# A change to a kernel

A Trainium2 kernel in raw Bass. Each change is traced through the code before it is run; then its result is given, and at the end why.

## The inputs

From the reference program:

~~~python
D_MODEL = 1024
BATCH = 1
SEQ = 128
DEPTH = 1
DEC_BATCH = 1
DEC_SEQ = 2048
PAST_LEN = 256
GRID_W = 64
MIX_POOL = D_MODEL // 2
POOL_WINDOWS = (2, 4, 8, 16)
N_POOL_GROUPS = len(POOL_WINDOWS)
POOL_GROUP_CH = MIX_POOL // N_POOL_GROUPS
SSD_INNER = D_MODEL - MIX_POOL
SSD_HEAD_DIM = 64
SSD_HEADS = SSD_INNER // SSD_HEAD_DIM
SSD_GROUPS = 2
SSD_STATE = 128
CONV_K = 5
CHUNK = 128
CONV_DIM = SSD_INNER + 2 * SSD_GROUPS * SSD_STATE
D_IN_PROJ = MIX_POOL + SSD_INNER + CONV_DIM + 2 * SSD_HEADS
N_EXPERTS = 16
EXPERT_FF = D_MODEL
CAPACITY_FACTOR = 2
N_MOD = 6
POS_BASE = 10000.0
EPS = 1e-6
kernel_name = 'hybrid_pool_ssd_ec_diffusion_step'
~~~

The reference program's inputs, by name, type and shape:

~~~text
x_prompt: float32 [1, 128, 1024]
x_sample: float32 [1, 2048, 1024]
state_ssm_fwd: float32 [1, 1, 8, 64, 128]
state_ssm_bwd: float32 [1, 1, 8, 64, 128]
c: float32 [1, 1024]
c_ctx: float32 [1024]
norm_mix_g: float32 [1, 1024]
w_ada: float32 [1, 1024, 6144]
b_ada: float32 [1, 6144]
w_in: float32 [1, 1024, 2064]
pool_w: float32 [1, 4, 128, 128]
pool_scale: float32 [1, 512]
conv_w: float32 [1, 5, 1024]
conv_b: float32 [1, 1024]
a_log_fwd: float32 [1, 8]
a_log_bwd: float32 [1, 8]
dt_bias_fwd: float32 [1, 8]
dt_bias_bwd: float32 [1, 8]
d_skip: float32 [1, 8]
ssm_norm_g: float32 [1, 512]
w_out: float32 [1, 1024, 1024]
norm_ffn_g: float32 [1, 1024]
w_router: float32 [1, 1024, 16]
w_gate: float32 [1, 16, 1024, 1024]
w_up: float32 [1, 16, 1024, 1024]
w_down: float32 [1, 16, 1024, 1024]
final_norm_g: float32 [1024]
~~~

## The kernel

This version passes the check below. Parts that the changes do not touch are left out, as marked.

~~~python
from contextlib import ExitStack
import numpy as np
import concourse.bass as bass
from concourse import mybir
F32 = mybir.dt.float32
F32R = mybir.dt.float32r
BF16 = mybir.dt.bfloat16
I32 = mybir.dt.int32
U32 = mybir.dt.uint32
ALU = mybir.AluOpType
ACT = mybir.ActivationFunctionType
AX_X = mybir.AxisListType.X
P = 128
D = 1024
KD = D // P
CTX, LAT = 128, 2048
T = CTX + LAT
NT = T // P
# ... lines 19 to 21 left out
H, HD, NS = 8, 64, 128
HH = 2 * H
# ... lines 24 to 27 left out
PAD = 8
UW = PAD + CTX + PAD + LAT + PAD
U_CTX, U_LAT = PAD, PAD + CTX + PAD
U_END = UW - PAD
# ... lines 32 to 92 left out
    def sb(self, name, shape, dt=F32):
        return self.ctx.enter_context(self.nc.sbuf_tensor(f"{self.stage}_{name}", shape, dt))
# ... lines 95 to 146 left out
def steady_group(j, m):
    return 4 * NM + NM * j + m
def bank_of(s):
    r = s - 4 * NM
    if 0 <= r < NM * Z_AT:
        return (5, 6, 7, 0)[r % 4]
    return 5 + s % 3 if r < 0 else (7, 6)[r % 2]
def bank_before(s):
    for r in range(s - 1, -1, -1):
        if bank_of(r) == bank_of(s):
            return r
    return None
def early_order():
    events, turned = [], NSTART
    for m in range(NM):
        while turned < NT and turned <= CHUNK_LAST[m] + (1 if m else 0):
            events.append(("turn", turned))
            turned += 1
        for q in range(4):
            events.append(("product", m, q))
            if q == 2:
                events.append(("dt_turn", m))
            if m + 1 < NM and turned < NT and turned <= CHUNK_LAST[m + 1] + 1:
                events.append(("turn", turned))
                turned += 1
    return events
def half_event(part, i):
    return NSTART * part + i + 1
def tile_event(i):
    return half_event(1, i) if i < NSTART else i + NSTART + 1
def turned_event(i):
    return i + 1 if i < 2 else i + 2
def slot_in(i, kk):
    return (kk, 4 + kk - 2)[kk // 2] if i < NSTART and kk < 4 else (2 + kk - 4, kk)[kk // 6] if i < NSTART else kk
def front(nc, g, io):
    with ExitStack() as ctx:
        k = Kit(nc, ctx, "front")
        bada, scond = k.sb("bada", [P, MOD_T]), k.sb("scond", [P, KD, STRIP])
        sel_dt = k.sb("sel_dt", [2 * HH, HH])
        stat = k.sb("stat", [P, 2, 4])
        sel = stat[:, :, 3]
        def shared(name, shape):
            with ExitStack() as short:
                return Kit(nc, short, "shared").sb(name, shape)
        whalf = None
        whi, wraw, wlo = [], [], []
        for buf in range(3):
            if buf == 2:
                whalf = shared("whalf", [P, KD // 2, 512])
                with ExitStack() as short:
                    kb = Kit(nc, short, "back")
                    xw, bt, st = kb.sb("xw", [P, 2, 512]), kb.sb("bt", [P, 2, 256]), kb.sb("st", [P, 4, NS])
            whi.append(k.sb(f"whi{buf}", [P, KD, P], F32R))
            wraw.append(shared(f"wraw{buf}", [P, KD, P]))
            wlo.append(k.sb(f"wlo{buf}", [P, KD, P], F32R))
        dtraw = shared("dtraw", [P, KD, 2 * HH])
        dtw = k.sb("dtw", [P, KD, 2 * HH], F32R)
        u = k.sb("u", [P, 2, UW])
        zst = k.sb("zst", [P, 512])
        with ExitStack() as early:
            ke = Kit(nc, early, "early")
            xin, xn = ke.sb("xin", [P, 2, D]), ke.sb("xn", [P, 2, D])
            prow, pcol = ke.sb("prow", [P, 2, 512]), ke.sb("pcol", [P, 512])
            pack, packb = ke.sb("pack", [NCOL, P]), ke.sb("packb", [MOD_T, P])
            row, ones_row = ke.sb("row", [1, NROW]), ke.sb("ones_row", [1, P])
            wa_slots = ke.sb("wa", [P, NB_FIRST, KD, 512])
            mod_row = ke.sb("mod_row", [P, NB_FIRST, 512])
        with ExitStack() as short:
            kb = Kit(nc, short, "back")
            hb, xb, tmp = kb.sb("hb", [P, NB_H, 512]), kb.sb("xb", [P, NB_X, 6, P]), kb.sb("tmp", [P, 512])
        acc = k.sb("acc", [P, 2, UW])
        g.kept_at = nc.sbuf_base
        g.dec, g.nacum, g.v_acum, g.wend = (k.sb(n, [P, NT, HH]) for n in ("dec", "nacum", "v_acum", "wend"))
        k.sb("gap", [P, 5632 - UW * 2 - 4 * NT * HH])
        hhi = k.sb("hhi", [P, KD, T], F32R)
        ht = shared("ht", [P, KD, T])
        hlo = k.sb("hlo", [P, KD, T], F32R)
        ps = k.ps("ps", [P, 8, 512])
        ps_t = [ps[:, 2 * b:2 * b + 2, :].rearrange("p a (k n) -> p (a k) n", n=P) for b in range(2)]
        ps_cols, ps_bada, ps_row = ps[:, 2, 0:NCOL], ps[:, 2, 128:128 + MOD_T], ps[:, 2, 256:256 + NROW]
        ps_dt = ps[:, 4, 0:NT * HH]
        ps_block, ps_mod = ps[:, 4, :], ps[:, 3, 0:8].rearrange("p (m w) -> p m w", w=2)
        ps_sums = [ps[:, 1, o:o + NT * H].rearrange("p (i h) -> p i h", h=H) for o in (0, 256)]
        ps_tot = ps[:, 2, 0:NT * HH].rearrange("p (i h) -> p i h", h=HH)
        ps_x, ps_b, ps_s = ps[:, 1:3, :], (ps[:, 0, 0:256], ps[:, 5, 0:256]), ps[:, 3:5, :]
        def sems(*names):
            return [k.sem(n) for n in names]
        vectors_loaded, consts_made, ones_made, turned, cols_copied, cond_ready, sel_made = sems(
            "vectors_loaded", "consts_made", "ones_made", "turned", "cols_copied", "cond_ready", "sel_made")
        wa_loaded = k.sems("wa_loaded", NB_FIRST)
        block_done, block_copied, mod_turned, mod_chain = sems("block_done", "block_copied", "mod_turned", "mod_chain")
        x_loaded, pos_loaded, pcol_loaded = k.sems("x_loaded", 2), k.sems("pos_loaded", 2), k.sem("pcol_loaded")
        xs_stored = k.dma_sems("xs_stored", 2)
        row_added = k.sem("row_added")
        pos_added, ssq_done, std_done, rstd_done, xn_done, xt_done = sems(
            "pos_added", "ssq_done", "std_done", "rstd_done", "xn_done", "xt_done")
        ht_act, ht_dve, hi_done, lo_done = sems("ht_act", "ht_dve", "hi_done", "lo_done")
        dtw_loaded, w_loaded = k.sem("dtw_loaded"), k.sems("w_loaded", 3)
        whi_done, wlo_done = k.sems("whi_done", 4), k.sems("wlo_done", 4)
        macro_done, u_done, dt_turned, dt_copied = sems("macro_done", "u_done", "dt_turned", "dt_copied")
        z_stored = k.dma_sem("z_stored")
        pads_zero, conv_chain, conv_done, silu_done = sems("pads_zero", "conv_chain", "conv_done", "silu_done")
        acc_stored, u_stored = k.dma_sems("acc_stored", 2), k.dma_sems("u_stored", 2)
        pool_chain, p_done = sems("pool_chain", "p_done")
        half_loaded, half_done, row_copied, row_turned, mod_added = sems(
            "half_loaded", "half_done", "row_copied", "row_turned", "mod_added")
        z_back, z_silu = sems("z_back", "z_silu")
        rate_chain, rate_act, sums_done = sems("rate_chain", "rate_act", "sums_done")
        V_MAG, V_RATE, V_SUMS = 2, 18, 21
        A_EXP, A_LN, A_DECAYS = 2, 3, 5
        st_loaded, st_turned, st_copied, xb_loaded = k.sem("st_loaded"), k.sem("st_turned"), k.sem("st_copied"), k.sems("xb_loaded", NB_X)
        xb_turned, xw_done, bt_done, bs_done, bh_chain, bh_done = sems(
            "xb_turned", "xw_done", "bt_done", "bs_done", "bh_chain", "bh_done")
        hb_stored = k.dma_sems("hb_stored", NB_H)
        g.back_stored = [(hb_stored[b], 16 * len(range(b, N_BACK + 1, NB_H))) for b in range(NB_H)]
        late_stored, z3_stored = k.dma_sem("late_stored"), k.dma_sem("z3_stored")
        w_in = io["w_in"][0].rearrange("(k p) n -> p k n", p=P)
        w_ada = io["w_ada"][0].rearrange("(k p) n -> p k n", p=P)
        mixed = io["mixed"]
        x_lat, x_ctx = io["x_sample"][0], io["x_prompt"][0]
        vecs = [
            (pack[C_LAT:C_LAT + 8, :], io["c"][0].rearrange("(r p) -> r p", p=P)),
            (pack[C_CTX:C_CTX + 8, :], io["c_ctx"].rearrange("(r p) -> r p", p=P)),
            (pack[G_MIX:G_MIX + 8, :], io["norm_mix_g"][0].rearrange("(r p) -> r p", p=P)),
            (pack[G_FFN:G_FFN + 8, :], io["norm_ffn_g"][0].rearrange("(r p) -> r p", p=P)),
            (pack[G_FIN:G_FIN + 8, :], io["final_norm_g"].rearrange("(r p) -> r p", p=P)),
            (pack[G_SSM:G_SSM + 4, :], io["ssm_norm_g"][0].rearrange("(r p) -> r p", p=P)),
            (pack[S_POOL:S_POOL + 4, :], io["pool_scale"][0].rearrange("(r p) -> r p", p=P)),
            (pack[B_CONV:B_CONV + 8, :], io["conv_b"][0].rearrange("(r p) -> r p", p=P)),
            (pack[W_CONV:W_CONV + 40, :], io["conv_w"][0].rearrange("k (r p) -> (k r) p", p=P)),
            (packb[:, :], io["b_ada"][0].rearrange("(r p) -> r p", p=P)),
            (row[:, 0:8], io["dt_bias_fwd"]), (row[:, 8:16], io["dt_bias_bwd"]),
            (row[:, 16:24], io["a_log_fwd"]), (row[:, 24:32], io["a_log_bwd"]),
            (row[:, 32:40], io["d_skip"]), (row[:, 40:104], io["edge_inv"]),
        ]
        order = early_order()
        NHALF = 2 * (NB - NB_FIRST)
        def wa(n):
            return wa_slots[:, BLOCK_SLOT[n], :, :]
        block = ctx.enter_context(nc.Block())
        def w_buffer(j):
            return j % 2
        def w_count(j):
            return 2 + j // 2
        @block.sync
        def _(sp):
            for dst_v, src in vecs:
# ... lines 294 to 328 left out
            sp.dma_start(dtraw[:, :, HH:2 * HH], w_in[:, :, 2048:2048 + HH]).then_inc(dtw_loaded, 16)
# ... lines 330 to 396 left out
        def _(pool):
# ... lines 398 to 409 left out
            for b in range(2):
                for lo, hi in ((0, U_CTX), (U_CTX + CTX, U_LAT), (U_END, UW)):
# ... lines 412 to 458 left out
        def _(pe):
# ... lines 460 to 473 left out
            def group(s, m, buf):
# ... lines 475 to 479 left out
                if buf is None:
                    for kk in range(KD):
                        for q, h in enumerate((hhi, hlo)):
                            mm = pe.matmul(ps[0:2 * HH, out, 0:n], dtw[:, kk, :], h[:, kk, t0:t0 + n],
                                           start=(kk == 0 and q == 0), stop=(kk == KD - 1 and q == 1))
                else:
                    for kk in range(KD):
                        for q, (wt, h) in enumerate(((whi, hhi), (whi, hlo), (wlo, hhi))):
# ... lines 488 to 490 left out
            def dt_turn(m):
                pe.wait_ge(sel_made, 2)
                pe.wait_ge(u_done, early_group(m, 0) + 1)
                for q in range(CHUNK_TILES[m]):
                    i = CHUNKS[m][0] // P + q
                    mm = pe.matmul(ps_dt[:, HH * i:HH * i + HH], zst[0:2 * HH, P * q:P * q + P], sel_dt[:, :],
                                   start=True, stop=True)
                mm.then_inc(dt_turned, 1)
            def mod_half(h):
# ... lines 500 to 502 left out
                elif h % 2 == 0:
# ... lines 504 to 525 left out
            def block_product(n):
                pe.wait_ge(wa_loaded[n], 16)
                for kk in range(KD):
                    strip = slice(STRIP * (kk % 4), STRIP * (kk % 4) + STRIP)
# ... lines 530 to 549 left out
            for what, *at in order:
                if what == "turn":
                    turn(at[0])
                elif what == "dt_turn":
                    dt_turn(at[0])
                else:
# ... lines 556 to 558 left out
                    if m == 0:
                        pe.wait_ge(wlo_done[q - 1 if q else 3], 1)
# ... lines 561 to 563 left out
            def sums():
                pe.wait_ge(rate_chain, V_RATE)
                pe.matmul(ps_sums[0], g.tri_le[:, :], g.dec[:, :, 0:H], start=True, stop=True)
                pe.matmul(ps_sums[1], g.tri_ge[:, :], g.dec[:, :, H:HH], start=True, stop=True)
# ... lines 568 to 601 left out
            for j, (kind, n) in enumerate(STEADY):
                pe.wait_ge(wlo_done[w_buffer(j)], w_count(j))
# ... lines 604 to 619 left out
        def _(act):
# ... lines 621 to 643 left out
            def split_part(part, i):
                b, v = i % 2, 0 if i == 0 else 1
                cols, parts = slice(P * i, P * i + P), slice(4 * part, 4 * part + 4)
# ... lines 647 to 656 left out
            def split_x(i):
                b, v = i % 2, 0 if i == 0 else 1
                cols = slice(P * i, P * i + P)
# ... lines 660 to 667 left out
            def split_w(buf, nth):
                act.wait_ge(w_loaded[buf], 16 * nth)
                act.activation(whi[buf][:, :, :], wraw[buf][:, :, :], ACT.Copy).then_inc(whi_done[buf], 1)
# ... lines 671 to 675 left out
            def early_out(m, q):
                s, n = early_group(m, q), CHUNKS[m][1]
                if q == 0:
# ... lines 679 to 681 left out
                    act.activation(zst[0:2 * HH, 0:n], ps[0:2 * HH, bank_of(s), 0:n], ACT.Copy).then_inc(u_done, 1)
                elif q == 3:
# ... lines 684 to 711 left out
            act.activation(dtw[:, :, 0:HH], dtraw[:, :, HH:2 * HH], ACT.Copy).then_inc(whi_done[3], 1)
# ... lines 713 to 718 left out
            for what, *at in order:
# ... lines 720 to 729 left out
                elif what == "product":
# ... lines 731 to 747 left out
            def rate_exp():
                act.activation(g.rows[:, R_ALOG:R_ALOG + HH], g.rows[:, R_ALOG:R_ALOG + HH], ACT.Exp).then_inc(rate_act, 1)
# ... lines 750 to 772 left out
            for j, (kind, n) in enumerate(STEADY):
# ... lines 774 to 781 left out
                elif j < POOL_AT + 2:
                    act.wait_ge(conv_done, j + 1)
                elif j < Z_AT + 2:
# ... lines 785 to 803 left out
                elif j == 1:
                    rate_log()
                elif j == 3:
                    rate_decays()
        @block.vector
        def _(dve):
# ... lines 810 to 812 left out
            dve.tensor_tensor(sel_dt[:, :], g.ident[0:2 * HH, 0:HH], g.ident[0:2 * HH, HH:2 * HH], ALU.add).then_inc(sel_made, 1)
# ... lines 814 to 826 left out
            def modulate_part(part, i):
                b, v = i % 2, 0 if i == 0 else 1
                cols = slice(P * i, P * i + P)
# ... lines 830 to 834 left out
            def low_part(part, i):
                cols, parts = slice(P * i, P * i + P), slice(4 * part, 4 * part + 4)
                dve.wait_ge(hi_done, half_event(part, i))
                dve.tensor_tensor(hlo[:, parts, cols], ht[:, parts, cols], hhi[:, parts, cols].bitcast(F32), ALU.subtract
                                  ).then_inc(lo_done, 1)
            def add_blocks(part):
# ... lines 841 to 846 left out
                kks = slice(4 * part, 4 * part + 4)
# ... lines 848 to 853 left out
            def modulate(i):
                b, v = i % 2, 0 if i == 0 else 1
                cols = slice(P * i, P * i + P)
# ... lines 857 to 861 left out
            def low(i):
                cols = slice(P * i, P * i + P)
                dve.wait_ge(hi_done, tile_event(i))
                dve.tensor_tensor(hlo[:, :, cols], ht[:, :, cols], hhi[:, :, cols].bitcast(F32), ALU.subtract
                                  ).then_inc(lo_done, 1)
            def split_w(buf, nth):
                dve.wait_ge(whi_done[buf], nth)
                dve.tensor_tensor(wlo[buf][:, :, :], wraw[buf][:, :, :], whi[buf][:, :, :].bitcast(F32),
                                  ALU.subtract).then_inc(wlo_done[buf], 1)
# ... lines 871 to 889 left out
            dve.wait_ge(whi_done[3], 1)
            dve.tensor_tensor(dtw[:, :, HH:2 * HH], dtraw[:, :, HH:2 * HH], dtw[:, :, 0:HH].bitcast(F32),
                              ALU.subtract).then_inc(wlo_done[3], 1)
# ... lines 893 to 930 left out
            def pooling(x):
# ... lines 932 to 944 left out
                link(dve.tensor_tensor(acc[:, 0, 1:UW], u[:, b, 0:UW - 1], u[:, b, 1:UW], ALU.add))
                while 2 * half < win:
# ... lines 947 to 949 left out
                    link(dve.tensor_tensor(acc[:, 1 - q, lo:UW - lo + 1], acc[:, q, lo - s:UW - lo + 1 - s],
                                           acc[:, q, lo + s:UW - lo + 1 + s], ALU.add))
# ... lines 952 to 954 left out
                link(dve.scalar_tensor_tensor(out[:, U_CTX:U_END], sums[:, U_CTX:U_END], 1.0 / win,
                                              u[:, b, U_CTX:U_END], ALU.mult, ALU.subtract))
                for first, stride, e in ((U_CTX, U_LAT - U_CTX, 0), (U_CTX + CTX - 8, U_END - U_CTX - CTX, 8)):
                    inv = g.rows[:, R_EDGE + 16 * p + e:R_EDGE + 16 * p + e + 8]
                    for seq in range(2):
                        o = first + seq * stride
                        link(dve.tensor_tensor(out[:, o:o + 8], sums[:, o:o + 8], inv, ALU.mult))
                        link(dve.tensor_tensor(out[:, o:o + 8], out[:, o:o + 8], u[:, b, o:o + 8], ALU.subtract))
# ... lines 963 to 975 left out
            def rate_start():
                dve.wait_ge(dt_copied, 1)
                bias = g.rows[:, R_DTB:R_DTB + HH].unsqueeze(1).broadcast_to([P, NT, HH])
# ... lines 979 to 981 left out
            def rate_softplus():
# ... lines 983 to 992 left out
                aexp = g.rows[:, R_ALOG:R_ALOG + HH].unsqueeze(1).broadcast_to([P, NT, HH])
                rate(dve.scalar_tensor_tensor(g.dec[:, :, :], v[:, :, :], -1.0, aexp, ALU.mult, ALU.mult), V_RATE)
            def rate_sums():
# ... lines 996 to 998 left out
                rate(dve.tensor_copy(g.v_acum[:, :, H:HH], ps_sums[1]))
                rate(dve.tensor_tensor(g.nacum[:, :, :], g.nacum[:, :, :], g.v_acum[:, :, :], ALU.subtract))
                rate(dve.tensor_tensor(g.wend[:, :, :], ps_tot, g.v_acum[:, :, :], ALU.subtract), V_SUMS)
# ... lines 1002 to 1004 left out
            def weigh(n):
# ... lines 1006 to 1008 left out
                w = g.wend[:, 16 - n, H:HH]
                dve.tensor_tensor(heads(xw[:, n % 2, :]), heads(ps_x[:, n % 2, :]), per_head(w), ALU.mult).then_inc(xw_done, 1)
            def carry(n):
# ... lines 1012 to 1016 left out
                dec = g.dec[:, 16 - n, H:HH]
# ... lines 1018 to 1035 left out
            for j, (kind, n) in enumerate(STEADY):
# ... lines 1037 to 1042 left out
                elif kind == "pool":
# ... lines 1044 to 1046 left out
                elif j == 2:
                    rate_sums()
                elif j == 4:
# ... lines 1050 to 1059 left out
N3 = 3 * HH
# ... lines 1061 to 1066 left out
def load_z(sp, g, io, i):
    b, cols = i % 2, slice(P * i, P * i + P)
    sp.dma_start(g.mz[:, b, :, :], io["mixed"][4:16, :, cols].rearrange("s p t -> p s t")).then_inc(g.mz_loaded[b], 16)
def load_rest(sp, g, io, i):
    b, cols = i % 2, slice(P * i, P * i + P)
    sp.dma_start(g.mp[:, b, :, :], io["mixed"][0:4, :, cols].rearrange("s p t -> p s t")).then_inc(g.mp_loaded[b], 16)
    sp.dma_start(g.xs[:, b, :], io["resid"][cols, :]).then_inc(g.xs_loaded[b], 16)
def prelude(nc, g, io):
    with ExitStack() as ctx:
        k = Kit(nc, ctx, "prelude")
        st = k.sb("st", [P, 4, NS])
        stack, rest = k.sb("stack", [P, NT, N3], BF16), k.sb("rest", [P, NT, HH])
        poolw, pick_col = k.sb("poolw", [P, 4, P]), k.sb("pick_col", [P, HH])
# ... lines 1080 to 1100 left out
        def _(pool):
# ... lines 1102 to 1116 left out
            last = slice(BARS + N_BAR, P)
# ... lines 1118 to 1179 left out
        def _(dve):
            for n in range(5):
                v = g.v_acum
                at = stack[:, :, HH * (n // 2):HH * (n // 2) + HH]
# ... lines 1184 to 1188 left out
                else:
                    ins = dve.tensor_tensor(rest[:, :, :], src[:, :, :], at, ALU.subtract)
                ins.then_inc(stack_chain, 1)
            dve.tensor_reduce(pick_col[:, :], g.ident[:, 0:N3].rearrange("p (n h) -> p h n", h=HH), AX_X, ALU.add
# ... lines 1193 to 1197 left out
            dve.tensor_copy(g.pick[0:BARS, :, :], pick_col[0:BARS, :].unsqueeze(2).broadcast_to([BARS, HH, P]))
# ... lines 1199 to 1203 left out
def mixer(nc, g, io):
    with ExitStack() as ctx:
# ... lines 1206 to 1247 left out
        def cols(i):
            return slice(P * i, P * i + P)
# ... lines 1250 to 1266 left out
        def fold_at(f):
            return f // 2, slice(512 * (f % 2), 512 * (f % 2) + 512)
# ... lines 1269 to 1296 left out
        def _(pool):
# ... lines 1298 to 1314 left out
            for kk in range(4, 6):
                pool.wait_ge(S["wo_hi"], kk - 3)
                pool.tensor_tensor(g.wolo[:, kk, :], g.wraw[:, kk, :], g.wohi[:, kk, :].bitcast(F32), ALU.subtract
# ... lines 1318 to 1335 left out
        def _(pe):
            def decay_rows(i, quads):
                for q in quads:
# ... lines 1339 to 1345 left out
                    elif i:
# ... lines 1347 to 1425 left out
            def project(i, half):
# ... lines 1427 to 1430 left out
                elif half == 0:
# ... lines 1432 to 1442 left out
                elif i == END - 1:
                    pe.wait_ge(S["xa_done"], i)
                elif i:
# ... lines 1446 to 1457 left out
            def fold(f):
                if f == 0:
                    pe.wait_ge(g.wo_loaded[0], 32)
                elif f == 2:
                    pe.wait_ge(S["xt_done"], 1)
                elif f == 4:
                    pe.wait_ge(g.wo_loaded[1], 32)
                elif f == FOLDS:
                    pe.wait_ge(S["so_out"], 2)
                elif f == 7:
# ... lines 1468 to 1484 left out
            def turn_rows(i, part):
# ... lines 1486 to 1489 left out
                elif i < END - 2:
# ... lines 1491 to 1577 left out
        def _(act):
# ... lines 1579 to 1616 left out
            def high(i):
# ... lines 1618 to 1627 left out
                elif i:
# ... lines 1629 to 1700 left out
        def _(dve):
            def weigh_x(i):
# ... lines 1703 to 1707 left out
                if i == 0:
                    dve.tensor_tensor(heads(xe[:, 1, :]), heads(xt[:, :]), per_head(g.wend[:, i, H:HH]), ALU.mult
# ... lines 1710 to 1735 left out
            def combine(i):
# ... lines 1737 to 1745 left out
                link(dve.tensor_tensor(heads(y3[:, :]), heads(b1[:, :]), per_head(g.eacum[:, i, H:HH]), ALU.mult))
# ... lines 1747 to 1757 left out
            def plain_low(kk):
                dve.wait_ge(S["wo_hi"], kk - 3)
                dve.tensor_tensor(g.wolo[:, kk, :], g.wraw[:, kk, :], g.wohi[:, kk, :].bitcast(F32), ALU.subtract
# ... lines 1761 to 1771 left out
            def low(i):
                hi, lo = parts_of(i)
                dve.wait_ge(S["mhi_done"], i + 1)
                dve.tensor_tensor(lo[:, 0:4, :], mp[:, i % 2, :, :], hi[:, 0:4, :].bitcast(F32), ALU.subtract)
                dve.tensor_tensor(lo[:, 4:8, :], my[:, :, :], hi[:, 4:8, :].bitcast(F32), ALU.subtract
# ... lines 1777 to 1787 left out
            def last_residual(half):
                b, n = END % 2, slice(512 * half, 512 * half + 512)
# ... lines 1790 to 1815 left out
            def fold_low(f):
                p, c = fold_at(f)
                dve.wait_ge(S["fold_hi"], f + 1)
                dve.tensor_tensor(g.wolo[:, p, c], fold_bank[f], g.wohi[:, p, c].bitcast(F32), ALU.subtract).then_inc(S["low_made"], 1)
# ... lines 1820 to 1877 left out
NC = 2 ** STEP - 1
# ... lines 1879 to 1887 left out
def selection(nc, g, io):
    assert CAP_C == 16
    with ExitStack() as ctx:
        k = Kit(nc, ctx, "selection")
        thr, after = k.sb("thr", [P, 1], I32), k.sb("after", [P, 1], I32)
        bits = k.sb("bits", [P, NTOP, NC], I32)
        ahead, cand = k.sb("ahead", [P, NC], I32), k.sb("cand", [P, NC], I32)
        keep, cnt, digit = k.sb("keep", [P, NC]), k.sb("cnt", [P, NC], BF16), k.sb("digit", [P, 1])
        times, shares, steps = k.sb("times", [P, NC]), k.sb("shares", [P, 2 * NLOW]), k.sb("steps", [P, 2 * NLOW])
        gap, ahead_f, cand_f = k.sb("gap", [P, 1]), k.sb("ahead_f", [P, NC]), k.sb("cand_f", [P, NC])
# ... lines 1898 to 1939 left out
        lat = slice(1, NT)
        block = ctx.enter_context(nc.Block())
        @block.sync
        def _(sp):
            for sem, value in g.rows_stored:
                sp.wait_ge(sem, value)
            for c in range(RAW):
                w = io[("w_gate", "w_up")[c % 2]][0].rearrange("e (k p) f -> e p k f", p=P)
                sp.dma_start(g.raw[:, c, :, :], w[0, :, :, CH * (c // 2):CH * (c // 2) + CH]).then_inc(g.w_loaded[c], 16)
        @block.gpsimd
        def _(pool):
# ... lines 1951 to 1979 left out
            split_gate(pool.tensor_tensor(rest[:, :, :], g.aff[:, :, :], gate[0], ALU.subtract), 2)
            split_gate(pool.tensor_copy(gate[1], rest[:, :, :]), 3)
            split_gate(pool.tensor_tensor(rest[:, :, :], rest[:, :, :], gate[1], ALU.subtract), 4)
# ... lines 1983 to 1990 left out
            step(pool.tensor_tensor(d_c, ranks_eq, need_c[:, :], ALU.subtract), C_RANKS_OUT + 2)
# ... lines 1992 to 1999 left out
            step(pool.tensor_tensor(apart_c[:, :, :], g.slots[:, 0:CAP_C].unsqueeze(1).broadcast_to([P, NE, CAP_C]),
                                    g.pos[:, 0, :].unsqueeze(2).broadcast_to([P, NE, CAP_C]), ALU.subtract), C_RANKS_OUT + 11)
# ... lines 2002 to 2008 left out
        def _(act):
# ... lines 2010 to 2017 left out
            def copy_half(row, half):
                dst = g.gm_rows[:, row, :] if row < 2 else g.fg
                cols = slice(512 * half, 512 * half + 512)
# ... lines 2021 to 2109 left out
        def _(dve):
# ... lines 2111 to 2116 left out
            dve.tensor_tensor(soft[:, :, :], g.aff[:, :, :], per_token(most[:, :]), ALU.subtract).then_inc(shifted, 1)
# ... lines 2118 to 2163 left out
            for n in range(NTOP):
# ... lines 2165 to 2168 left out
                if n + 1 < NTOP:
                    link(dve.tensor_tensor(ahead[:, :], thr[:, :].broadcast_to([P, NC]), bits[:, n + 1, :], ALU.bitwise_or))
# ... lines 2171 to 2175 left out
                if n + 1 < NTOP:
                    mark(dve.scalar_tensor_tensor(cand[:, :], every, float(1 << low), ahead[:, :], ALU.mult, ALU.add))
# ... lines 2178 to 2180 left out
            dve.tensor_scalar(over[:, :], affT[:, :], start, None, ALU.subtract)
            link(dve.tensor_scalar(after[:, :], thr[:, :], float(1 << (BITS - STEP * NTOP)), None, ALU.add))
            keep_upper(over[:, :])
            link(dve.tensor_tensor(gap[:, :], after[:, :].bitcast(F32), start, ALU.subtract))
            link(dve.tensor_scalar(steps[:, :], shares[:, :], gap[:, :], None, ALU.mult))
            for part in range(2):
# ... lines 2187 to 2202 left out
                if part == 0:
                    link(dve.tensor_scalar(over[:, :], affT[:, :], base[:, 0:1], None, ALU.subtract))
# ... lines 2205 to 2213 left out
            link(dve.tensor_tensor(need[:, :], cap[:, :], ps_cnt[:, :], ALU.subtract))
# ... lines 2215 to 2224 left out
CH = 256
NCH = 12
RAW, RING = 3, 4
# ... lines 2228 to 2242 left out
def experts(nc, g, io):
    with ExitStack() as ctx:
        k = Kit(nc, ctx, "experts")
        raw, w_loaded = g.raw, g.w_loaded
        whi, wlo = k.sb("whi", [P, RING, KD, CH], F32R), k.sb("wlo", [P, RING, KD, CH], F32R)
# ... lines 2248 to 2274 left out
        x_last = raw[:, 0, :, :].rearrange("p (a k) c -> p a (k c)", a=2)
        x_ctx = raw[:, 1, 0:KD // 2, :].rearrange("p k c -> p (k c)")
        lump = raw[:, 1, KD // 2:KD, :].rearrange("p (n k) c -> p n (k c)", n=2)
        gated = raw[:, 2, :, :].rearrange("p (h k) c -> p h (k c)", h=2)
        settled = k.sem("settled")
        whi_done, wlo_done = k.sem("whi_done"), k.sem("wlo_done")
# ... lines 2281 to 2321 left out
        RAW_END = 16 * NE * NCH // RAW
        AHEAD = [(3,), (4, 5), (6, 7), (8, 9), (10, 11), (12,), (13,), (14,)]
        @block.sync
        def _(sp):
            sp.nop().then_inc(settled, 1)
            def body(e, first, left):
                for c in range(NCH):
                    if first and c < RAW:
                        continue
                    w, col = (wd, c - 8) if c >= 8 else ((wg, wu)[c % 2], c // 2)
                    hold(sp, settled, (wlo_done, e * NCH + (c - RAW + 1)))
                    src = w[bass.ds(e, 1), :, :, CH * col:CH * col + CH].rearrange("o p k f -> (o p) k f")
                    sp.dma_start(raw[:, c % RAW, :, :], src).then_inc(w_loaded[c % RAW], 16)
            loops(body, sp)
            sp.wait_ge(wlo_done, NE * NCH)
# ... lines 2337 to 2341 left out
        def _(pool):
# ... lines 2343 to 2402 left out
            pool.wait_ge(wlo_done, LAST * NCH + 10)
# ... lines 2404 to 2429 left out
        def _(pe):
# ... lines 2431 to 2439 left out
            def bank_free(turn):
# ... lines 2441 to 2443 left out
                elif old >= KD:
# ... lines 2445 to 2475 left out
            def last_rows(n):
# ... lines 2477 to 2480 left out
                elif n == 1:
# ... lines 2482 to 2504 left out
            def product(dst, c, m, rhi, rlo, hidden_from=None, by_halves=False):
                cols = slice(P * m, P * m + P)
                for kk in range(KD):
# ... lines 2508 to 2511 left out
                    for q, (w, r) in enumerate(((whi, rhi), (whi, rlo), (wlo, rhi))):
                        mm = pe.matmul(dst, w[:, c % RING, kk, cols], r[:, kk, :], start=(kk == 0 and q == 0),
# ... lines 2514 to 2516 left out
            def body(e, first, left):
# ... lines 2518 to 2521 left out
                for ft in range(KD):
                    for kind in range(2):
                        c = 2 * (ft // 2) + kind
                        bank = (2 * ft + kind) % 4
                        if ft < 2:
                            if not first:
                                pe.wait_ge(yt_done, e * 8 + (2 * ft + kind - 3))
                        else:
                            pe.wait_ge((silu_done, hid_done)[kind], e * 8 + (ft - 1))
                        if ft % 2 == 0:
                            pe.wait_ge(wlo_done, e * NCH + (c + 1))
                        product(ps_r[:, bank, 0:ROWS], c, ft % 2, xhi, xlo, by_halves=first and ft == 0 and kind == 0)
                    if not first and ft < 4:
                        rows_out(e - 1, ft)
                    if left > 0:
                        rows_in(e + 1, ft)
                for dt in range(KD):
# ... lines 2539 to 2544 left out
                    if dt % 2 == 0:
                        pe.wait_ge(wlo_done, e * NCH + (8 + dt // 2 + 1))
# ... lines 2547 to 2572 left out
        def free_after(e, c):
            n = c - RING
            base = 0
            if n < 0:
                n, base = n + NCH, -24
# ... lines 2578 to 2580 left out
        def _(act):
            def split(e, c, first):
                if c >= NCH:
                    e, c, first = e + 1, c - NCH, False
                act.wait_ge(w_loaded[c % RAW], e * (16 * NCH // RAW) + (16 * (c // RAW) + 16))
                if not (first and c < RING):
                    act.wait_ge(ring_done, free_after(e, c))
                act.activation(whi[:, c % RING, :, :], raw[:, c % RAW, :, :], ACT.Copy).then_inc(whi_done, 1)
# ... lines 2589 to 2597 left out
            def keep_half(half):
                act.wait_ge(yt_done, NE * 8 - 4 + 4 * half)
                kk = slice(4 * half, 4 * half + 4)
                act.activation(kept_c[:, kk, NE - 1, :], yt[:, kk, CAP_L:ROWS], ACT.Copy).then_inc(ctx_kept, 1)
            def gate_context(n):
                h, half = n // 2, n % 2
                act.wait_ge(ctx_turned, C_OUT[n])
                if n == 0:
                    act.wait_ge(wlo_done, NE * NCH)
# ... lines 2607 to 2647 left out
            def start_high(half):
                act.wait_ge(xf_act, 2 * half + 2)
                act.wait_ge(xf_dve, 2 * half + 2)
                kk = slice(4 * half, 4 * half + 4)
# ... lines 2652 to 2657 left out
                               ).then_inc(xhi_done, 1)
            def body(e, first, left):
                for ft in range(KD):
                    act.wait_ge(ring_done, e * 24 + (2 * ft + 1))
                    if not (first and ft < 2):
                        act.wait_ge(hid_done, e * 8 + (ft - 1))
                    act.activation(sg[:, ft % 2, :], ps_r[:, (2 * ft) % 4, 0:ROWS], ACT.Silu).then_inc(silu_done, 1)
                    ahead = AHEAD[ft // 2]
                    if ft % 2 < len(ahead):
                        split(e, ahead[ft % 2], first)
                    act.wait_ge(hid_done, e * 8 + (ft + 1))
                    act.activation(hhi[:, ft, :], hid[:, ft % 2, :], ACT.Copy).then_inc(hhi_done, 1)
                    if left > 0 and ft % 2 == 0:
                        rows_in(e + 1, ft)
                    if not first and ft == 1:
                        keep_context(e - 1)
                    square_beside(e, ft)
                for dt in range(KD):
                    if left == 0 and 3 <= dt < 6:
                        gate_context(dt - 3)
                    if left == 0 and dt == 6:
                        square_last(0)
                        square_last(1)
                    act.wait_ge(ring_done, e * 24 + (17 + dt))
                    if dt == 0 and not first:
                        act.wait_ge(outt_done, e * 4)
                        act.wait_ge(ctx_kept, e)
                    act.activation(yt[:, dt, :], ps_r[:, dt % 4, 0:ROWS], ACT.Copy).then_inc(yt_done, 1)
                    ahead = AHEAD[4 + dt // 2]
                    if dt % 2 < len(ahead) and not (left == 0 and ahead[dt % 2] >= NCH):
                        split(e, ahead[dt % 2], first)
                    if dt == 2 and left > 0:
                        rows_high(e + 1)
                    square_beside(e, KD + dt)
                    if left == 0 and dt == 3:
                        keep_half(0)
            for kk in range(0, 6, 2):
                context_in(kk)
            split(0, 0, True)
            split(0, 1, True)
            context_in(6)
            context_high(0)
            split(0, 2, True)
            rows_in(0, 0)
            rows_in(0, 2)
            start_high(0)
            rows_in(0, 4)
            rows_in(0, 6)
            start_high(1)
            loops(body, act)
            keep_half(1)
            square_before()
            square_context(0)
            gate_context(3)
            square_last(2)
            square_last(3)
            act.wait_ge(ctx_chain, C_SSQ)
            spread_of(F_LAST, 2)
            square_context(1)
            act.wait_ge(ctx_chain, C_SSQ_CTX)
            spread_of(F_CTX, 1)
        @block.vector
        def _(dve):
            hots = Chain(dve, hot_chain)
            idxs = Chain(dve, idx_chain)
            outs = Chain(dve, out_idx)
            def split(e, c):
                if c >= NCH:
                    e, c = e + 1, c - NCH
                dve.wait_ge(whi_done, e * NCH + (c + 1))
                dve.tensor_tensor(wlo[:, c % RING, :, :], raw[:, c % RAW, :, :], whi[:, c % RING, :, :].bitcast(F32),
                                  ALU.subtract).then_inc(wlo_done, 1)
            def one_hot(e):
                hots.start(e)
                if not first_tiles(e, 1):
                    dve.wait_ge(comp_done, e)
                dve.tensor_copy(val_e[:, :, :], g.vals[:, 1:NT, bass.ds(e, 1), :].rearrange("p t o v -> p t (o v)"))
                hots.link(dve.tensor_copy(pos_e[:, :], g.pos[:, 1:NT, bass.ds(e, 1)].rearrange("p t o -> p (t o)")))
                for t in range(NT - 1):
                    ins = dve.tensor_scalar(onehot[:, t, :], g.slots[:, :], pos_e[:, t:t + 1], None, ALU.is_equal)
                ins.then_inc(hot_done, 1)
                hots.end(e)
            def indices(e):
                idxs.start(e)
                if not first_tiles(e, 1):
                    dve.wait_ge(gathered, e * 32)
                    move(1, 0)
                dve.wait_ge(comp_done, e + 1)
                idxs.link(dve.tensor_copy(got[:, :, 0:NV], ps_i[:, :, 0:NV]))
                dve.scalar_tensor_tensor(idx[0][:, :], got[:, :, 0], float(P), got[:, :, 1], ALU.mult, ALU.add
                                         ).then_inc(idx_done, 1)
                idxs.link(dve.tensor_tensor(gate[0][:, :], got[:, :, 3], got[:, :, 4], ALU.add))
                dve.tensor_tensor(gate[0][:, :], gate[0][:, :], got[:, :, 2], ALU.add)
                idxs.end(e)
            def move(to, frm):
                dve.tensor_copy(idx[to][:, :], idx[frm][:, :])
                idxs.link(dve.tensor_copy(gate[to][:, :], gate[frm][:, :]))
            def take_out(e):
                outs.start(e)
                if not first_tiles(e, 1):
                    dve.wait_ge(added, e * 32)
                dve.tensor_copy(idx[2][:, :], idx[1][:, :])
                outs.link(dve.tensor_copy(gate[2][:, :], gate[1][:, :]))
                outs.end(e)
            def rows_in(e, kk):
                dve.wait_ge(xin_done, e * 8 + (kk + 1))
                src = start_bank(KD + kk) if first_tiles(e, 1) else ps_x[:, 1, :]
                dve.tensor_scalar(xf[:, kk, :], src[:, 0:CAP_L], g.scale_m[:, kk, 1:2],
                                  g.mod[:, SH_M + kk, 1:2], ALU.mult, ALU.add).then_inc(xf_dve, 1)
            def rows_low(e):
                dve.wait_ge(xhi_done, e + START)
                dve.tensor_tensor(xlo[:, :, 0:CAP_L], xf[:, :, :], xhi[:, :, 0:CAP_L].bitcast(F32), ALU.subtract)
                context_low(e).then_inc(xlo_done, 1)
            def start_low(half):
                dve.wait_ge(xhi_done, half + 2)
                kk = slice(4 * half, 4 * half + 4)
                ins = dve.tensor_tensor(xlo[:, kk, 0:CAP_L], xf[:, kk, :], xhi[:, kk, 0:CAP_L].bitcast(F32), ALU.subtract)
                ins.then_inc(xlo_done, 1)
            def context_low(e):
                return dve.tensor_tensor(xlo[:, :, CAP_L:ROWS], kept_c[:, :, bass.ds(e, 1), :].rearrange("p k o c -> p k (o c)"),
                                         xhi[:, :, CAP_L:ROWS].bitcast(F32), ALU.subtract)
            def rows_out(e, f, last=False):
                a, half = f // 2, f % 2
                cols = slice(512 * half, 512 * half + 512)
                dve.wait_ge(outt_done, e * 4 + (f + 1))
                if last and half == 0:
                    bulk_wait(dve, a, True)
                dve.scalar_tensor_tensor(yo[:, a, cols], ps_o[:, :], gate[2][:, a:a + 1], g.gm_rows[:, 1, cols],
                                         ALU.mult, ALU.mult).then_inc(yo_done, 1)
            steps = [0]
            def step(ins, reached=None):
                steps[0] += 1
                ins.then_inc(ctx_chain, 1)
                dve.wait_ge(ctx_chain, steps[0])
                assert reached in (None, steps[0])
            def gate_context():
                step(dve.memset(mask_c[:, :, :], 0.0))
                step(dve.tensor_reduce(owner[:, :], g.ident[:, :].rearrange("p (e c) -> p e c", c=CAP_C), AX_X, ALU.add))
                dve.tensor_copy(mask_c[:, 0, 0:NE // 2], owner[:, :])
                step(dve.tensor_copy(mask_c[:, 1, NE // 2:NE], owner[:, :]))
                step(dve.tensor_tensor(share_c[:, :, :], got_c[:, :, :, 3], got_c[:, :, :, 4], ALU.add))
                step(dve.tensor_tensor(share_c[:, :, :], share_c[:, :, :], got_c[:, :, :, 2], ALU.add))
                step(dve.tensor_tensor(share_c[:, :, :], share_c[:, :, :], mask_c[:, :, :], ALU.mult))
                step(dve.tensor_reduce(gate_c[:, :], share_c[:, :, :], AX_X, ALU.add))
                for h in range(2):
                    step(dve.tensor_scalar(token_c[:, h, :], g.slots[:, 0:P], got_c[:, h, 0, 1:2], None, ALU.is_equal))
            def context_in(kk):
                dve.wait_ge(ctx_turned, kk + 1)
                step(dve.tensor_scalar(kept_c[:, kk, :, :].rearrange("p e c -> p (e c)"), start_bank(kk)[:, 0:NE * CAP_C],
                                       g.scale_m[:, kk, 0:1], g.mod[:, SH_M + kk, 0:1], ALU.mult, ALU.add),
                     kk // 2 + 1)
            def scale_rows(rows, at, stage):
                dve.wait_ge(std_done, stage)
                std, root = (fst[:, at:at + len(rows), n] for n in (1, 2))
                step(dve.reciprocal(root, std))
                for n, ap in enumerate(rows):
                    dve.scalar_tensor_tensor(ap, ap, root[:, n:n + 1], g.fg[:, :], ALU.mult, ALU.mult).then_inc(norm_done, 1)
            def scale_bulk(i):
                for q, (lo, hi) in enumerate(GROUPS):
                    if i == lo:
                        dve.wait_ge(std_done, q + 1)
                        dve.reciprocal(fst[:, lo:hi, 2], fst[:, lo:hi, 1]).then_inc(root_chain, 1)
                        dve.wait_ge(root_chain, q + 1)
                rows = bulk_rows(i)
                dve.scalar_tensor_tensor(rows, rows, fst[:, i, 2:3], g.fg[:, :], ALU.mult, ALU.mult).then_inc(norm_done, 1)
            def scale_beside(e, step):
                for i in beside(SCALES, e, step):
                    scale_bulk(i)
            def last_indices():
                dve.tensor_scalar(idx_y[:, 0, :], idx[2][:, :], -float(CTX), None, ALU.add)
                step(dve.tensor_scalar(idx_y[:, 1, :], idx[1][:, :], -float(CTX), None, ALU.add), C_SAVED)
            def last_rows(n):
                a, half = HALVES[n]
                cols = slice(512 * half, 512 * half + 512)
                turn = n if n < 2 else 3 - n
                dve.wait_ge(outt_done, LAST * 4 + n + 1)
                step(dve.scalar_tensor_tensor(lump[:, turn, :], last_bank(n), gate[1][:, a:a + 1], g.gm_rows[:, 1, cols], ALU.mult, ALU.mult))
                if n == 0:
                    dve.wait_ge(gathered, G_LAST)
                dve.tensor_tensor(x_last[:, a, cols], x_last[:, a, cols], lump[:, turn, :], ALU.add).then_inc(last_added, 1)
            def last_context(half):
                cols = slice(512 * half, 512 * half + 512)
                dve.wait_ge(ctx_turned, C_SUM[half])
                if half == 0:
                    dve.wait_ge(w_loaded[1], RAW_END + 16)
                step(dve.tensor_tensor(lump[:, half, :], ps_r[:, 1 + half, :], g.gm_rows[:, 0, cols], ALU.mult))
                dve.tensor_tensor(x_ctx[:, cols], x_ctx[:, cols], lump[:, half, :], ALU.add).then_inc(last_added, 1)
            def scale_before():
                scale_rows([xg[:, a, :] for a in range(2)], F_BEFORE, S_BEFORE)
            def join_squares(at, n, reached):
                step(dve.tensor_tensor(fst[:, at:at + n, 0], fst[:, at:at + n, 0], fst[:, at:at + n, 5], ALU.add), reached)
            def finish():
                last_context(0)
                last_rows(2)
                scale_before()
                last_rows(3)
                dve.wait_ge(sq_done, F_BEFORE + 7)
                join_squares(F_LAST, 2, C_SSQ)
                scale_rows([x_last[:, 0, :], x_last[:, 1, :]], F_LAST, S_LAST)
                last_context(1)
                dve.wait_ge(sq_done, F_BEFORE + 8)
                join_squares(F_CTX, 1, C_SSQ_CTX)
                scale_rows([x_ctx], F_CTX, S_CTX)
            def body(e, first, left):
                for ft in range(KD):
                    ahead = AHEAD[ft // 2]
                    if ft % 2 < len(ahead):
                        split(e, ahead[ft % 2])
                    dve.wait_ge(ring_done, e * 24 + (2 * ft + 2))
                    dve.wait_ge(silu_done, e * 8 + (ft + 1))
                    dve.tensor_tensor(hid[:, ft % 2, :], sg[:, ft % 2, :], ps_r[:, (2 * ft + 1) % 4, 0:ROWS], ALU.mult
                                      ).then_inc(hid_done, 1)
                    dve.wait_ge(hhi_done, e * 8 + (ft + 1))
                    dve.tensor_tensor(hlo[:, ft, :], hid[:, ft % 2, :], hhi[:, ft, :].bitcast(F32), ALU.subtract
                                      ).then_inc(hlo_done, 1)
                    if not first and ft < 4:
                        rows_out(e - 1, ft, left == 0)
                    if left > 0 and ft % 2 == 1:
                        rows_in(e + 1, ft)
                    if left == 0 and ft == 0:
                        last_indices()
                    scale_beside(e, ft)
                for s in range(4, 8):
                    for c in AHEAD[s]:
                        if not (left == 0 and c >= NCH):
                            split(e, c)
                        if left == 0 and c == 10:
                            scale_bulk(12)
                            scale_bulk(13)
                    for dt in (2 * s - 8, 2 * s - 7):
                        scale_beside(e, KD + dt)
                        if left == 0 and 4 <= dt < 6:
                            last_rows(dt - 4)
                    if s == 4 and left > 0:
                        take_out(e)
                        if left > 1:
                            one_hot(e + 2)
                    if s == 5 and left > 0:
                        rows_low(e + 1)
                    if s == 6 and left > 1:
                        indices(e + 2)
                if left == 1:
                    idxs.start(NE)
                    dve.wait_ge(gathered, NE * 32)
                    move(1, 0)
            one_hot(0)
            indices(0)
            for kk in range(1, KD, 2):
                context_in(kk)
            one_hot(1)
            dve.wait_ge(xhi_done, 1)
            context_low(0)
            split(0, 0)
            indices(1)
            rows_in(0, 1)
            rows_in(0, 3)
            rows_in(0, 5)
            rows_in(0, 7)
            start_low(0)
            start_low(1)
            split(0, 1)
            split(0, 2)
            gate_context()
            loops(body, dve)
            finish()
def build(nc, io):
    Kit.used.clear()
    with ExitStack() as ctx:
        k = Kit(nc, ctx, "kept")
        class G:
            pass
        g = G()
        g.ident, g.ones = k.sb("ident", [P, P]), k.sb("ones", [P, P])
        g.tri_le, g.tri_ge = k.sb("tri_le", [P, P]), k.sb("tri_ge", [P, P])
        g.cols, g.rows = k.sb("cols", [P, NCOL]), k.sb("rows", [P, NROW])
        g.mod = k.sb("mod", [P, MOD_T, 2])
        g.scale_a, g.scale_m = k.sb("scale_a", [P, KD, 2]), k.sb("scale_m", [P, KD, 2])
        g.eps = k.sb("eps", [P, 1])
        g.dt_raw = k.sb("dt_raw", [P, NT, HH])
        front(nc, g, io)
        give_back(nc)
        g.logits = k.sb("logits", [P, T])
        g.rstd, g.shift_l = k.sb("rstd", [P, NT]), k.sb("shift_l", [P, 2, NE])
        g.aff = k.sb("aff", [P, NT, NE])
        with ExitStack() as part:
            kk = Kit(nc, part, "ssd")
            g.identb = kk.sb("identb", [P, P], BF16)
            g.acum_t, g.pick = kk.sb("acum_t", [P, T], BF16), kk.sb("pick", [P, HH, P], BF16)
# ... lines 2946 to 2948 left out
            g.eacum = kk.sb("eacum", [P, NT, HH])
# ... lines 2950 to 2953 left out
            kk.sb("kept_sums", [P, 4, NT, HH])
# ... lines 2955 to 2966 left out
        g.raw, g.w_loaded = k.sb("raw", [P, RAW, KD, CH]), k.sems("w_loaded", RAW)
# ... lines 2968 to 3009 left out
~~~

## The check

Each version is built for the chip and then run in the instruction-level simulator with its race detector on. The run must end, and the outputs must be finite and agree with the reference within bounds. A version can fail by a data race, a semaphore race, a deadlock, NaN or inf, wrong values, a read of memory that it has not written, or a refusal by the build. The simulator fills memory that was never written with NaN and refuses most reads of bytes that still belong to an earlier tile.

## Change 1, to the kernel above

~~~diff
--- before.py
+++ after.py
@@ -217,7 +217,7 @@
         acc = k.sb("acc", [P, 2, UW])
         g.kept_at = nc.sbuf_base
         g.dec, g.nacum, g.v_acum, g.wend = (k.sb(n, [P, NT, HH]) for n in ("dec", "nacum", "v_acum", "wend"))
-        k.sb("gap", [P, 5632 - UW * 2 - 4 * NT * HH])
+        k.sb("gap", [P, 5608 - UW * 2 - 4 * NT * HH])
         hhi = k.sb("hhi", [P, KD, T], F32R)
         ht = shared("ht", [P, KD, T])
         hlo = k.sb("hlo", [P, KD, T], F32R)
~~~

### Trace

1. The diff has one hunk. The unnamed `gap` tensor in `front` goes from `5632 - UW * 2 - 4 * NT * HH` to `5608 - ...` fp32 columns. `hhi`, `ht` and `hlo`, allocated after it, each start 24 floats (96 bytes) lower per partition. No semaphore, PSUM bank, shape or instruction is altered.

2. Sizes. `UW` = 8+128+8+2048+8 = 2200, so `acc` holds 4400 floats. `NT` = 17 and `HH` = 16, so `dec`, `nacum`, `v_acum` and `wend` take 4·272 = 1088. The gap was 5632-4400-1088 = 144 and is now 120, still positive, so the allocation is legal. Total use shrinks, so no space fault arises. 96 bytes is a whole number of fp32 words and also a multiple of 32, so rounding does not obviously absorb the shift, and element alignment holds.

3. Does 5632 stand for anything? The `early` ExitStack closes before `acc` is allocated, and so does the `back` one, so `early`, `back` and `acc` start at one address; call it offset 0. In `early`: `xin` [P,2,1024] is 0..2047, `xn` is 2048..4095, `prow` [P,2,512] is 4096..5119, `pcol` [P,512] is 5120..5631, and `pack` starts at 5632. The old `hhi` start was exactly the end of `pcol`. The new start, 5608, lies inside it.

4. Which bytes meet? `hhi` is [P, KD, T], and its first 24 floats are `hhi[:, 0, 0:24]`. They now share bytes with `pcol[:, 488:512]`. In the split helpers, `cols = slice(P * i, P * i + P)` and `parts = slice(4 * part, 4 * part + 4)`: part 0 of tile 0 covers k = 0, columns 0..127, so it includes all 24. The overlap spans all 128 partitions.

5. Is `pcol` dead by then? `prow` has two slots and `pos_loaded` is `k.sems("pos_loaded", 2)`, a per-tile stream. `pcol` has a single slot and a single `pcol_loaded`. `GRID_W` = 64 and a tile has 128 tokens, so each latent tile covers two whole grid rows and its column embedding is the same. The shape fits one load serving latent tiles 1 to 16. The instructions adding it are among the lines left out, but the buffers support that reading.

6. Could all those additions finish before tile 0 reaches `hhi`? `xin` and `xn` have two slots and `ps_t` two PSUM buffers. `early_order` starts with `turned = NSTART` and interleaves turns with products: for m = 0, with tiles up to `CHUNK_LAST[0]` already turned, it emits `("product", 0, 0)`, and later tiles are turned between products. Products read `hhi`, so tile 0 is in `hhi` before late tiles pass through the two-slot input buffers. `pcol` therefore has to survive the first `hhi` write. A middle tile such as 8 and the last, 16, would read `pcol[:, 488:512]` after it holds the rounded tile 0 values.

7. Does a semaphore order the write with the nearby additions? `low_part` waits on `hi_done`, and the split follows modulation of its own tile, signalled per tile. Position addition has its own chain, `x_loaded`, `pos_loaded`, `pos_added`, on the input side. Input of the next tiles runs ahead of the split of tile 0, bounded by the two slots. A guard for this pair would need the `hhi` write to wait for every `pcol` reader. Step 6 makes that circular for late tiles, so no such guard can exist in this order. The additions of late tiles are ordered after the write, as in step 6, while the ones running ahead have no evident edge. The exact waits are left out.

8. Other overlaps of `hhi`. `pack`, `packb`, `row`, `ones_row` and `wa` still lie under it, each 24 floats further into it. `pack` was under `hhi[:, 0, 0:128]`, tile 0, and is now at columns 24..151, reaching tile 1. The later start of tile 1 relative to tile 0 makes this less pressing. `wa` begins at 6120, formerly column 488, now 512, tile 4 instead of tile 3. Modulation already needs the first blocks. No stronger fault appears here.

9. `ht` and `hlo` move together, since `shared` releases `ht` before `hlo` is allocated, so their mutual overlay is kept. `dec` to `wend` precede the gap and keep their addresses; `g.kept_at` is unchanged.

10. Weighing: the certain fault is that tile 0's `hhi` write lands in the last 24 columns of a live `pcol`. It would corrupt latent inputs, giving finite wrong values if every access were ordered. The ACT write and the additions running ahead belong to separate chains, and no edge between them is evident in the printed lines, so the race detector is expected to report the conflict before outputs are compared. Wrong values is the second possibility.

Verdict before the run: it fails with a data race (chance of passing: 4 in 100).

### Result

The version read memory that it had not written, or went out of bounds.

~~~text
RuntimeError: Attempt to read data for sbuf tensor early_pcol (id: 41) accessed memory that's potentially conflicting with
  - front_hhi (line 94, 
~~~

## Why change 1 failed

Another version passed the same check. Against the failing version:

~~~diff
--- before.py
+++ after.py
@@ -217,7 +217,7 @@
         acc = k.sb("acc", [P, 2, UW])
         g.kept_at = nc.sbuf_base
         g.dec, g.nacum, g.v_acum, g.wend = (k.sb(n, [P, NT, HH]) for n in ("dec", "nacum", "v_acum", "wend"))
-        k.sb("gap", [P, 5608 - UW * 2 - 4 * NT * HH])
+        k.sb("gap", [P, 5632 - UW * 2 - 4 * NT * HH])
         hhi = k.sb("hhi", [P, KD, T], F32R)
         ht = shared("ht", [P, KD, T])
         hlo = k.sb("hlo", [P, KD, T], F32R)
@@ -2727,6 +2727,14 @@
                 dve.wait_ge(whi_done, e * NCH + (c + 1))
                 dve.tensor_tensor(wlo[:, c % RING, :, :], raw[:, c % RAW, :, :], whi[:, c % RING, :, :].bitcast(F32),
                                   ALU.subtract).then_inc(wlo_done, 1)
+            def split_half(e, c, half):
+                kk = slice(KD // 2 * half, KD // 2 * half + KD // 2)
+                if half == 0:
+                    dve.wait_ge(whi_done, e * NCH + (c + 1))
+                ins = dve.tensor_tensor(wlo[:, c % RING, kk, :], raw[:, c % RAW, kk, :], whi[:, c % RING, kk, :].bitcast(F32),
+                                        ALU.subtract)
+                if half == 1:
+                    ins.then_inc(wlo_done, 1)
             def one_hot(e):
                 hots.start(e)
                 if not first_tiles(e, 1):
@@ -2861,7 +2869,9 @@
             def body(e, first, left):
                 for ft in range(KD):
                     ahead = AHEAD[ft // 2]
-                    if ft % 2 < len(ahead):
+                    if ft == KD - 1:
+                        split_half(e, ahead[1], 0)
+                    elif ft % 2 < len(ahead):
                         split(e, ahead[ft % 2])
                     dve.wait_ge(ring_done, e * 24 + (2 * ft + 2))
                     dve.wait_ge(silu_done, e * 8 + (ft + 1))
@@ -2870,6 +2880,8 @@
                     dve.wait_ge(hhi_done, e * 8 + (ft + 1))
                     dve.tensor_tensor(hlo[:, ft, :], hid[:, ft % 2, :], hhi[:, ft, :].bitcast(F32), ALU.subtract
                                       ).then_inc(hlo_done, 1)
+                    if ft == KD - 1:
+                        split_half(e, ahead[1], 1)
                     if not first and ft < 4:
                         rows_out(e - 1, ft, left == 0)
                     if left > 0 and ft % 2 == 1:
~~~

The failure comes from `k.sb("gap", [P, 5608 - UW * 2 - 4 * NT * HH])`. Counted from the common start of the `early` tensors and `acc`, `xin` and `xn` take 4096 floats, `prow` 1024 and `pcol` 512, so `pcol` ends at 5632. `acc` (4400), the four `[P, NT, HH]` tensors (1088) and the gap, now 120 instead of 144, put `hhi` at 5608. `hhi[:, 0, 0:24]`, part of tile 0, therefore shares 96 bytes per partition with `pcol[:, 488:512]`.

The message names that pair: a read of `early_pcol` touched memory that conflicts with `front_hhi`. Likely an early tile's high part was written into `hhi` and a later tile's position addition then read `pcol`. The rule applied is the check's own: most reads of bytes that still belong to another tensor are refused.

Hunk 1 restores 5632, so `hhi` starts exactly where `pcol` ends. That is a cure, because the bytes no longer meet.

A chip has one memory there. Since products of the first chunk read `hhi` before later tiles are turned, a later addition would take tile 0's values as position data, so a chip would likely be harmed too (not run).

The trace in hindsight. Steps 3, 4 and 6 reached the cause. Step 10 chose the wrong class: "the race detector is expected to report the conflict before outputs are compared". It compared the race only with wrong values and never with the stated rule that the simulator "refuses most reads of bytes that still belong to an earlier tile", which covers a `pcol` read after an `hhi` write. Step 6 had already found reads that must follow that write, which is this rule's case on every schedule, while step 7 had only possible unordered pairs. Step 7's "no such guard can exist" is sound for late tiles, but it argues for a refused read, not for a race.

Step 8's offsets are right, but calling the move of `pack` to columns 24..151 "less pressing" tested no wait. Step 2's remark on rounding was settled only by the message: the shift did reach `hhi`.

To carry over. When a filler between overlaid tensors changes size, add up both layouts from their common start and see whether a boundary was exact. If a live tensor of the other layout is then read after the new owner's write, this simulator can refuse the read itself, so weigh that class before a race.
